# A change to a kernel

A Trainium2 kernel in raw Bass. Each change is traced through the code before it is run; then its result is given, and at the end why.

## The inputs

From the reference program:

~~~python
D_MODEL = 1024
BATCH = 1
SEQ = 512
DEPTH = 1
N_HEADS = 8
HEAD_DIM = 64
ATTN_WIDTH = N_HEADS * HEAD_DIM
IDX_HEADS = 4
IDX_DIM = 64
TOPK_MAX = 256
Q_BLOCK = 128
POOL_WINDOWS = (2, 4, 8, 16)
POOL_GROUPS = 4
POOL_GROUP_DIM = 128
POOL_WIDTH = POOL_GROUPS * POOL_GROUP_DIM
D_FF = 2816
CONV_WIDTH = 3
EPS = 1e-6
N_MOD = 6
IN_SIZES = (ATTN_WIDTH, ATTN_WIDTH, ATTN_WIDTH,
            IDX_HEADS * IDX_DIM, IDX_DIM, IDX_HEADS,
            POOL_WIDTH,
            D_MODEL, D_MODEL)
IN_TOTAL = sum(IN_SIZES)
kernel_name = "hybrid_dsa_pool_convffn_block"
_drawn_inputs = setup_inputs
def setup_inputs(seed: int = 0) -> dict:
    key = jax.random.key(seed)
    ks = jax.random.split(key, 20)
    f = jnp.float32
    D = D_MODEL
    nrm = lambda k, shape, fan: jax.random.normal(k, shape, f) * (fan ** -0.5)
    return {
        "x": jax.random.normal(ks[0], (BATCH, SEQ, D), f),
        "c": jax.random.normal(ks[1], (BATCH, D), f),
        "w_ada": nrm(ks[2], (DEPTH, D, N_MOD * D), D) * 0.5,
        "b_ada": jax.random.normal(ks[3], (DEPTH, N_MOD * D), f) * 0.02,
        "norm1_g": 1.0 + 0.05 * jax.random.normal(ks[4], (DEPTH, D), f),
        "w_in": nrm(ks[5], (DEPTH, D, IN_TOTAL), D),
        "q_norm_g": 1.0 + 0.05 * jax.random.normal(ks[6], (DEPTH, HEAD_DIM), f),
        "k_norm_g": 1.0 + 0.05 * jax.random.normal(ks[7], (DEPTH, HEAD_DIM), f),
        "w_attn_br": nrm(ks[8], (DEPTH, ATTN_WIDTH, D), ATTN_WIDTH),
        "w_pool_grp": nrm(ks[9], (DEPTH, POOL_GROUPS, POOL_GROUP_DIM, POOL_GROUP_DIM), POOL_GROUP_DIM),
        "pool_scale": 1.0 + 0.1 * jax.random.normal(ks[10], (DEPTH, POOL_WIDTH), f),
        "w_pool_br": nrm(ks[11], (DEPTH, POOL_WIDTH, D), POOL_WIDTH),
        "w_out": nrm(ks[12], (DEPTH, D, D), D),
        "norm2_g": 1.0 + 0.05 * jax.random.normal(ks[13], (DEPTH, D), f),
        "w_up": nrm(ks[14], (DEPTH, D, 2 * D_FF), D),
        "conv_w": nrm(ks[15], (DEPTH, CONV_WIDTH, 2 * D_FF), CONV_WIDTH),
        "conv_b": jax.random.normal(ks[16], (DEPTH, 2 * D_FF), f) * 0.02,
        "w_down": nrm(ks[17], (DEPTH, D_FF, D), D_FF),
    }
def setup_inputs(seed=0):
    import zlib
    import numpy as np
    out = dict(_drawn_inputs(seed))
    spreads = {}
    factors = {'norm1_g': 3.005,
     'q_norm_g': 8.0,
     'k_norm_g': 8.0,
     'pool_scale': 3.569,
     'norm2_g': 3.736,
     'conv_b': 8.0}
    for name, (base, spread) in spreads.items():
        noise = np.random.default_rng([zlib.crc32(name.encode()), seed]).standard_normal(out[name].shape)
        drawn = base * np.exp(spread * noise) if base else spread * noise
        out[name] = __import__('jax').numpy.asarray(drawn.astype(out[name].dtype))
    for name, factor in factors.items():
        out[name] = (out[name] * factor).astype(out[name].dtype)
    return out
~~~

## The kernel

This version passes the check below. Parts that the changes do not touch are left out, as marked.

~~~python
from contextlib import ExitStack
import concourse.bass as bass
from concourse import mybir
F32 = mybir.dt.float32
F32R = mybir.dt.float32r
ALU = mybir.AluOpType
ACT = mybir.ActivationFunctionType
AX_X = mybir.AxisListType.X
P = 128
S, D, FF = 512, 1024, 2816
H, HD = 8, 64
IH = 4
TOPK = 128
TAPS = 3
EPS = 1e-6
NT = S // P
# ... lines 17 to 23 stand in the diff
C_Q, C_K, C_V, C_QI, C_KI = 0, 512, 1024, 1536, 1792
C_U = C_KI + HD + IH
C_GA, C_GP = C_U + 512, C_U + 512 + D
V_ADA, V_NORM1, V_NORM2, V_POOL, V_Q, V_K, V_END = 0, 48, 56, 64, 68, 69, 70
BIG = 1e32
FUTURE = -3.0e38
TAKEN = -3.4e38
TAKEN_BELOW = -3.2e38
NSTAGE = 3
NRING = 3
NBANK = 3
def slope(h):
    return 2.0 ** (-8.0 * (h + 1) / H)
def offset(i):
    return i * (i + 1) // 2 * P
NPAIRS = offset(NT)
STEPS = NT * H
SLOTS = STEPS + 4
ORDER = (0, 3, 1, 2)
FILLERS = tuple((kind, m + n) for kind, m in (("gp", 2), ("pb", 0), ("gp", 4), ("pb", 2), ("gp", 6), ("pb", 4),
                                              ("pb", 6), ("ga", 0), ("ga", 2)) for n in range(2))
MC, WC = 480, NT * 2 * H
ROW_LOADS = 11
# ... lines 47 to 53 stand in the diff
    "qi": ("in", C_QI, KD, "dve", 2), "kw": ("in", C_KI, KD, "dve", 1), "q": ("in", C_Q, KD, "dve", 2),
    "u": ("in", C_U, KD, "act", 2), "v": ("in", C_V, KD, "act", 2), "k": ("in", C_K, KD, "act", 2),
    "gp": ("in", C_GP, KD, "act", 2), "ga": ("in", C_GA, KD, "act", 2), "pb": ("pb", 0, KA, "dve", 4),
    "ab": ("ab", 0, KA, "dve", 4), "wo": ("out", 0, KD, "dve", 2),
}
class Schedule:
    def __init__(self):
        self.items = []
        self.last_use = []
        self.open = {}
        self.units = []
        self.item_of = []
        self.unit = {}
        self.chunk = {}
        self.bank = []
        self.before = []
        self.drains = []
        self.mods = KD
    def mod(self, j, q):
        self.items.append(("mod", j, q))
        self.mods += 2
        self.last_use.append(("mod", self.mods))
    def stage(self, w, columns, k0, k1, chunks):
        self.items.append(("w", w, columns, k0, k1, chunks))
        self.last_use.append(None)
        return len(self.items) - 1
    def split(self, item, part, name=None):
        self.units.append((self.items[item][4] - self.items[item][3], part))
        self.item_of.append(item)
        self.last_use[item] = ("unit", len(self.units))
        if name is not None:
            self.unit[name] = len(self.units) - 1
    def opens(self, name, drain):
        n = len(self.chunk)
        banks = NBANK - 1 if name in FILLERS else NBANK
        b = (self.bank[-1] + 1) % banks if n else 0
        self.before.append(max((k for k in range(n) if self.bank[k] == b), default=None))
        self.bank.append(b)
        self.chunk[name] = n
        self.drains.append(drain)
    def product(self, kind, m):
        if kind == "mg":
            self.units.append((1, m))
            self.item_of.append(None)
            self.unit[kind, m] = len(self.units) - 1
# ... lines 99 to 105 left out
def schedule():
# ... lines 107 to 113 left out
    for n, name in enumerate(FILLERS):
# ... lines 115 to 139 left out
def build_layer(nc, x, c, w_ada, b_ada, norm1_g, w_in, q_norm_g, k_norm_g, w_attn_br, w_pool_grp, pool_scale,
                w_pool_br, w_out, norm2_g, w_up, conv_w, conv_b, w_down, out):
    sch = schedule()
    drained_count = []
    so_far = {"act": 0, "dve": 0}
    for who in sch.drains:
        so_far[who] += 1
        drained_count.append((who, so_far[who]))
# ... lines 148 to 157 left out
    with ExitStack() as ctx:
        at = [nc.sbuf_base + (-nc.sbuf_base) % 32]
        def place(name, shape, dt, where=None):
# ... lines 161 to 163 left out
            if where is None:
# ... lines 165 to 180 left out
        stat = place("stat", [P, 3, NT * 2 * H], F32)
        tstat = place("tstat", [P, 4, NT], F32)
        alibi = place("alibi", [P, NT * H], F32)
        wi = place("wi", [P, NT * IH], F32)
        top8 = place("top8", [P, NT, 8], F32)
        smax = place("smax", [P, STEPS], F32)
        sbias = place("sbias", [P, STEPS], F32)
        ssum = place("ssum", [P, STEPS], F32)
        sinv = place("sinv", [P, STEPS], F32)
        hT_at = at[0]
        hT = place("hT", [P, 2, KD, S], F32R)
# ... lines 192 to 204 left out
        qT = arena("qT", [P, 2, KA, S], F32R, 0)
        kT = arena("kT", [P, 2, KA, S], F32R, 16)
        vS = arena("vS", [P, NT, 2, H, HD], F32R, 32)
# ... lines 208 to 211 left out
        qiT = arena("qiT", [P, 2, 2, S], F32R, 64)
        kiT = arena("kiT", [P, 2, S], F32R, 72)
# ... lines 214 to 244 left out
        banks = [ctx.enter_context(nc.psum_tensor(f"bank{n}", [P, S], F32)) for n in range(8)]
        SC, PT, OB = banks[3:5], banks[5:7], banks[7]
        HEADS = (OB, banks[2])
        def sem(name):
            return ctx.enter_context(nc.semaphore(name))
# ... lines 250 to 263 left out
        drained = {"act": sem("drained_act"), "dve": sem("drained_dve")}
# ... lines 265 to 294 left out
        kn_ok = sem("kn_ok")
        k_hi = sem("k_hi")
        k_lo = sem("k_lo")
        part_hi = sem("part_hi")
        wi_t = sem("wi_t")
        wi_row = sem("wi_row")
        wi_ok = sem("wi_ok")
        i_dot = sem("i_dot")
        i_relu = sem("i_relu")
        i_sum = sem("i_sum")
        sel_ok = sem("sel_ok")
        v_t = sem("v_t")
        v_hi = sem("v_hi")
        v_lo = sem("v_lo")
        w_step = sem("w_step")
        w_ok = sem("w_ok")
        pad_ok = sem("pad_ok")
        p_ok = sem("p_ok")
        p_hi = sem("p_hi")
        p_lo = sem("p_lo")
        linear = sem("linear")
        score = sem("score")
        logit_ok = sem("logit_ok")
        bias_ok = sem("bias_ok")
        exp_ok = sem("exp_ok")
        prob_ok = sem("prob_ok")
        prob_t = sem("prob_t")
# ... lines 322 to 329 stand in the diff
        x2_sq = sem("x2_sq")
        x2_add = sem("x2_add")
        x2_sum = sem("x2_sum")
        y_tap = sem("y_tap")
        silu_ok = sem("silu_ok")
        g_ok = sem("g_ok")
        gu_hi = sem("gu_hi")
        gu_lo = sem("gu_lo")
        out_t = sem("out_t")
        out_ok = sem("out_ok")
        class Progress:
            def __init__(self, eng, step):
                self.eng, self.step, self.n, self.last = eng, step, {}, None
            def did(self, ins, signal=None):
                signal = self.step if signal is None else signal
                self.n[id(signal)] = self.n.get(id(signal), 0) + 1
                ins.then_inc(signal, 1)
                self.last = (signal, self.n[id(signal)])
                return self.last
            def settle(self, mark=None):
                signal, n = mark or self.last
                self.eng.wait_ge(signal, n)
        def bank(name):
            return banks[sch.bank[sch.chunk[name]]]
        def await_chunk(eng, name):
            eng.wait_ge(used, sch.unit[name] + 1)
        def await_drained(eng, name):
            who, n = drained_count[sch.chunk[name]]
            eng.wait_ge(drained[who], n)
        def await_bank(eng, name):
            before = sch.before[sch.chunk[name]]
            if before is not None:
                who, n = drained_count[before]
                eng.wait_ge(drained[who], n)
# ... lines 364 to 370 left out
        def unit_source(n):
            nk, part = sch.units[n]
            item = sch.item_of[n]
            if item is None:
# ... lines 375 to 385 left out
        def _(sp):
            def load_item(n):
                item = sch.items[n]
                if n >= NSTAGE:
                    kind, count = sch.last_use[n - NSTAGE]
                    sp.wait_ge({"mod": mod_sum, "unit": low}[kind], count)
# ... lines 392 to 426 left out
            for r, src in ((V_Q, q_norm_g), (V_K, k_norm_g)):
                for half in range(2):
                    sp.dma_start(rows[r:r + 1, 0, half * HD:(half + 1) * HD], src).then_inc(rows_in, 16)
# ... lines 430 to 440 left out
            for n, item in enumerate(sch.items):
                if item[:3] == ("w", "up", (3 * P, FF + 3 * P)):
                    sp.wait_ge(used, sch.unit["wo", KD - 1] + 1)
# ... lines 444 to 452 left out
        def _(pool):
# ... lines 454 to 466 left out
            pool.affine_select(out=halves[:, 0:1], in_=halves[:, 0:1], compare_op=ALU.is_gt, fill=0.0, base=HD,
                               pattern=[[0, 1]], channel_multiplier=-1).then_inc(consts, 1)
            pool.affine_select(out=halves[:, 1:2], in_=halves[:, 1:2], compare_op=ALU.is_ge, fill=0.0, base=-HD,
# ... lines 470 to 483 left out
            def window_sums(g):
                pool.wait_ge(drained["act"], drained_count[sch.chunk["u", g]][1])
# ... lines 486 to 491 left out
                while have < WINDOWS[g]:
                    if have > 1:
                        pool.wait_ge(w_step, adds[0])
                    dst = wsum[0] if src is not wsum[0] else wsum[1]
# ... lines 496 to 508 left out
            def k_low(m):
                pool.wait_ge(k_hi, m + 1)
                pool.tensor_tensor(kT[:, 1, m, :], kraw[:, m, :], kT[:, 0, m, :].bitcast(F32),
                                   ALU.subtract).then_inc(k_lo, 1)
            def through(name):
                low_parts(sch.unit[name] + 1)
            def mod_rows(j, q):
                item = sch.items.index(("mod", j, q))
                await_item(pool, item)
                if q == 0:
                    pool.wait_ge(used, sch.unit["mg", KA - 2] + 1)
# ... lines 520 to 552 left out
            for n, name in enumerate(FILLERS):
# ... lines 554 to 556 left out
            for m in range(1, KD - 1):
                low_parts(min(sch.unit["wo", m] + 3, sch.unit["wo", KD - 1] + 1))
# ... lines 559 to 564 left out
        def _(act):
            me = Progress(act, act_step)
            made = [0]
            def high_parts(upto):
                while made[0] < min(upto, len(sch.units)):
                    n = made[0]
                    if sch.item_of[n] is None:
# ... lines 572 to 577 left out
                    me.did(act.activation(unit_split(n, 0), unit_source(n), ACT.Copy), high)
                    made[0] += 1
            def chunk(name):
                await_chunk(act, name)
                high_parts(sch.unit[name] + 1 + NRING)
            def store_copy(m):
# ... lines 584 to 586 left out
                me.did(act.activation(ost[:, m % 2, :, :], PT[m % 2][:, :].rearrange("p (t f) -> p t f", t=NT),
                                      ACT.Copy), out_ok)
# ... lines 589 to 596 left out
            for k in range(KD):
                if k % 2 == 0:
                    act.wait_ge(x_t, k + 1)
                    me.did(act.activation(xT[:, k, :], (SC + PT)[k % 4][:, :], ACT.Copy), x_kept[0])
            act.wait_ge(mean_ok, 1)
            me.did(act.activation(tstat[:, 2, :], tstat[:, 1, :], ACT.Sqrt), root_ok)
            for half in range(2):
                act.wait_ge(mod_first, 1)
                me.did(act.activation(mrow[:, half * S:(half + 1) * S], banks[half][0:1, :], ACT.Copy), mod_row)
            high_parts(NRING)
            def h_high(which, shift):
                act.wait_ge(mod_ok, shift + (2 if shift == 0 else 1))
                for k in range(KD):
                    act.wait_ge(n_ok, which * KD + k + 1)
                    me.did(act.activation(hT[:, 0, k, :], nrm[:, k % 2, :], ACT.Identity,
                                          bias=mod[:, shift * KD + k:shift * KD + k + 1]), h_hi)
            h_high(0, 0)
            for m in range(2):
                chunk(("qi", m))
                me.did(act.activation(qiT[:, 0, m, :], bank(("qi", m))[:, :], ACT.Copy), part_hi)
            chunk(("kw", 0))
            b = bank(("kw", 0))
            me.did(act.activation(wiT[0:IH, :], b[HD:HD + IH, :], ACT.Copy), wi_row)
            me.did(act.activation(kiT[0:HD, 0, :], b[0:HD, :], ACT.Copy), part_hi)
            me.did(act.activation(kiT[HD:P, 0, :], b[0:HD, :], ACT.Copy), part_hi)
            def index_relu(n):
                i = n // IH + 1
                act.wait_ge(i_dot, n + 1)
                if n >= 2:
                    act.wait_ge(i_sum, n - 1)
                me.did(act.activation(relu[:, n % 2, 0:(i + 1) * P], SC[n % 2][:, 0:(i + 1) * P], ACT.Relu,
                                      scale=HD ** -0.5), i_relu)
# ... lines 629 to 632 left out
            for m in range(KA):
                for k in index_steps(m)[:3]:
                    index_relu(k)
                chunk(("q", m))
                squared(m, ("q", m))
                me.did(act.activation(qT[:, 0, m, :], bank(("q", m))[:, :], ACT.Copy, scale=qgain[:, 0:1]), part_hi)
                for k in index_steps(m)[3:]:
                    index_relu(k)
            def v_high(m):
                act.wait_ge(v_t, m + 1)
                me.did(act.activation(vS[:, :, 0, 2 * m:2 * m + 2, :],
                                      PT[m % 2][:, :].rearrange("p (t h d) -> p t h d", t=NT, h=2), ACT.Copy), v_hi)
            def v_raw(m):
                chunk(("v", m))
                if m >= 2:
                    act.wait_ge(v_t, m - 1)
                me.did(act.activation(vraw[:, m % 2, :], bank(("v", m))[:, :], ACT.Copy), drained["act"])
            def mixed(g):
                name = ("mg", g)
                chunk(name)
                me.did(act.activation(mix[:, 0, g, :], bank(name)[:, :], ACT.Copy,
                                      scale=vec[:, V_POOL + g:V_POOL + g + 1]), part_hi)
            def k_spread(m):
                src = stat[:, 2, :].rearrange("p (t h) -> p t h", h=2 * H)[:, :, H + 2 * m:H + 2 * m + 2]
                if m == 0:
                    act.wait_ge(qk_inv, 1)
                me.did(act.activation(kroot[:, m, :].rearrange("p (t h d) -> p t h d", t=NT, h=2),
                                      src.unsqueeze(3).to_broadcast([P, NT, 2, HD]), ACT.Copy), kroot_ok)
            def k_high(m):
                act.wait_ge(kn_ok, m + 1)
                me.did(act.activation(kT[:, 0, m, :], kraw[:, m, :], ACT.Copy), k_hi)
            def u_raw(g):
                chunk(("u", g))
                if g >= 2:
                    act.wait_ge(p_ok, g - 1)
                me.did(act.activation(u[g % 2][:, PAD:PAD + S], bank(("u", g))[:, :], ACT.Copy), drained["act"])
            def pooled_high(g):
                act.wait_ge(p_ok, g + 1)
                if g >= 2:
                    act.wait_ge(used, sch.unit["mg", g - 2] + 1)
                me.did(act.activation(pooled[g % 2][:, 0, :], pmean[g % 2][:, :], ACT.Copy), p_hi)
            def k_raw(m):
                chunk(("k", m))
                squared(KA + m, ("k", m))
                me.did(act.activation(kraw[:, m, :], bank(("k", m))[:, :], ACT.Copy), drained["act"])
            def pool_gate(m):
                chunk(("gp", m))
                me.did(act.activation(ypool[:, m, :], bank(("gp", m))[:, :], ACT.Tanh, scale=0.5), drained["act"])
# ... lines 681 to 704 left out
            me.did(act.activation(stat[:, 1, :], stat[:, 0, :], ACT.Sqrt), qk_root)
            for m in range(KA):
                k_spread(m)
            pool_gate(0)
            k_high(0)
            mixed(KA - 1)
            k_high(1)
            def alibi_terms(t):
                h, i = step_of(t)
                n = (i + 1) * P
                if t == 0:
                    act.wait_ge(sel_ok, NT - 1)
                if t >= 2:
                    act.wait_ge(exp_ok, t - 1)
                me.did(act.activation(logit[:, t % 2, 0:n], dsel[:, offset(i):offset(i + 1)], ACT.Copy,
                                      scale=alibi[:, i * H + h:i * H + h + 1]), linear)
            alibi_terms(0)
            k_high(2)
            k_high(3)
            pool_gate(1)
            def gate(n):
                chunk(("ga", n))
                if n == 0:
                    act.wait_ge(used, sch.unit["pb", KD - 1] + 1)
                if n >= 4:
# ... lines 730 to 739 stand in the diff
                    h, i = step_of(t)
                    n = (i + 1) * P
                    act.wait_ge(bias_ok, t + 1)
                    if t >= 2:
                        act.wait_ge(prob_t, t - 1)
                    r = i * 2 * H + h
                    me.did(act.activation(prob[:, t % 2, 0:n], logit[:, t % 2, 0:n], ACT.Exp,
                                          bias=sbias[:, t:t + 1], scale=stat[:, 2, r:r + 1],
                                          accum_out=ssum[:, t:t + 1]), exp_ok)
                if 2 <= t < STEPS + 2:
                    n = (step_of(t - 2)[1] + 1) * P
                    act.wait_ge(prob_t, t - 1)
                    if t >= 4:
                        act.wait_ge(pv_ok, t - 3)
                    me.did(act.activation(pT[:, t % 2, 0, 0:n], PT[t % 2][:, 0:n], ACT.Copy), pt_hi)
                if t and filler(t - 1)[1] == "low":
                    kind, m = filler(t - 1)[0]
                    if kind == "gp":
                        pool_gate(m)
                    if kind == "ga":
                        gate(m)
                    if kind == "pb":
                        chunk((kind, m))
            gate(3)
            def load_mid(n):
                j, q = divmod(n, KD // 2)
                if n == 0:
                    act.wait_ge(exp_ok, STEPS)
                if n == 1:
                    act.wait_ge(used, sch.unit["pb", KD - 1] + 1)
# ... lines 770 to 773 left out
            def merged_high(m):
                act.wait_ge(m_ok, m + 1)
                me.did(act.activation(merged[:, 0, m, :], msum[:, m % 2, :], ACT.Copy, scale=0.5), m_hi)
            load_mid(0)
            load_mid(1)
            for m in range(0, KD, 2):
                for n in (m, m + 1):
                    chunk(("ab", n))
# ... lines 782 to 787 left out
            for m in range(KD):
                chunk(("wo", m))
# ... lines 790 to 802 left out
            def last_tap(kind, m, y):
                col = m if kind == "ua" else KF + m
                chunk((kind, m))
# ... lines 806 to 808 left out
            def gu_high(m):
                act.wait_ge(g_ok, m + 1)
                me.did(act.activation(guT[:, 0, m, :], ya[:, m % 2, :], ACT.Copy), gu_hi)
# ... lines 812 to 821 left out
            for m in range(0, KD, 2):
                for n in range(sch.unit["dn", m] - 4, sch.unit["dn", m] + 2):
                    act.wait_ge(used, n + 1)
                    high_parts(n + 1 + NRING)
                    if m and n == sch.unit["dn", m] - 2:
# ... lines 827 to 831 left out
        def _(dve):
# ... lines 833 to 835 left out
            def vectors():
# ... lines 837 to 841 left out
                me.did(dve.tensor_scalar(qgain[:, :], vec[:, V_Q:V_Q + 1], HD ** -0.5, None, ALU.mult), vecs)
                dve.wait_ge(consts, 11)
                me.did(dve.reciprocal(invn[:, :], invn[:, :]))
            def mod_row_of(j, k):
                q, r = divmod(k, 2)
# ... lines 847 to 899 left out
            def norm(which, shift):
                dve.wait_ge(root_b, which + 1)
                me.settle()
                def low_part(k):
                    dve.wait_ge(h_hi, which * KD + k + 1)
                    me.did(dve.scalar_tensor_tensor(
                        out=hT[:, 1, k, :], in0=nrm[:, k % 2, :], scalar=mod[:, shift * KD + k:shift * KD + k + 1],
                        in1=hT[:, 0, k, :].bitcast(F32), op0=ALU.add, op1=ALU.subtract), h_lo)
                for k in range(KD):
                    if k >= 2:
                        dve.wait_ge(h_lo, which * KD + k - 1)
                    me.did(dve.scalar_tensor_tensor(out=nrm[:, k % 2, :], in0=xT[:, k, :], scalar=gs[:, which, k:k + 1],
                                                    in1=SC[0][:, :], op0=ALU.mult, op1=ALU.mult), n_ok)
# ... lines 913 to 916 left out
            for k in range(1, KD, 2):
                dve.wait_ge(x_t, k + 1)
                me.did(copy_of(xT[:, k, :], (SC + PT)[k % 4][:, :]), x_kept[1])
# ... lines 920 to 930 left out
            def low_of(out_ap, full, hi, signal):
                me.did(dve.tensor_tensor(out_ap, full, hi.bitcast(F32), ALU.subtract), signal)
            for m in range(2):
                dve.wait_ge(part_hi, m + 1)
                low_of(qiT[:, 1, m, :], bank(("qi", m))[:, :], qiT[:, 0, m, :], drained["dve"])
            dve.wait_ge(part_hi, 4)
            b = bank(("kw", 0))
            me.did(dve.tensor_tensor(kiT[HD:P, 1, :], b[0:HD, :], kiT[0:HD, 0, :].bitcast(F32), ALU.subtract))
            low_of(kiT[0:HD, 1, :], b[0:HD, :], kiT[0:HD, 0, :], drained["dve"])
# ... lines 940 to 943 left out
            def index_sum(n):
                i, h = n // IH + 1, n % IH
                acc = row_of(iscore, i)
                dve.wait_ge(i_relu, n + 1)
# ... lines 948 to 969 left out
            for n in range(KA):
                for k in index_steps(n)[:3]:
                    index_sum(k)
                dve.wait_ge(part_hi, 4 + n + 1)
                me.did(dve.scalar_tensor_tensor(out=qT[:, 1, n, :], in0=bank(("q", n))[:, :], scalar=qgain[:, 0:1],
                                                in1=qT[:, 0, n, :].bitcast(F32), op0=ALU.mult, op1=ALU.subtract),
                       drained["dve"])
                for k in index_steps(n)[3:]:
                    index_sum(k)
            def v_low(m):
                dve.wait_ge(v_hi, m + 1)
                low_of(vS[:, :, 1, 2 * m:2 * m + 2, :], PT[m % 2][:, :].rearrange("p (t h d) -> p t h d", t=NT, h=2),
                       vS[:, :, 0, 2 * m:2 * m + 2, :], v_lo)
            def mixed(g):
                dve.wait_ge(part_hi, 4 + KA + g + 1)
                me.did(dve.scalar_tensor_tensor(out=mix[:, 1, g, :], in0=bank(("mg", g))[:, :],
                                                scalar=vec[:, V_POOL + g:V_POOL + g + 1],
                                                in1=mix[:, 0, g, :].bitcast(F32),
                                                op0=ALU.mult, op1=ALU.subtract), drained["dve"])
# ... lines 989 to 1002 left out
            def k_normed(m):
                dve.wait_ge(kroot_t, m + 1)
                me.did(dve.scalar_tensor_tensor(out=kraw[:, m, :], in0=kraw[:, m, :], scalar=vec[:, V_K:V_K + 1],
                                                in1=(SC + PT)[m][:, :], op0=ALU.mult, op1=ALU.mult), kn_ok)
# ... lines 1007 to 1032 left out
            me.did(dve.tensor_scalar(stat[:, 0, :], OB[:, 0:NT * 2 * H], 1.0 / HD, EPS, ALU.mult, ALU.add), qk_mean)
            dve.wait_ge(qk_root, 1)
            me.did(dve.reciprocal(stat[:, 2, :], stat[:, 1, :]), qk_inv)
            for h in range(H):
                me.did(dve.tensor_scalar(alibi[:, :].rearrange("p (t h) -> p h t", h=H)[:, h, :],
                                         stat[:, 1, :].rearrange("p (t h) -> p h t", h=2 * H)[:, h, :],
                                         -slope(h), None, ALU.mult))
            k_normed(0)
            mixed(KA - 1)
            k_normed(1)
            k_normed(2)
            k_normed(3)
            for t in range(SLOTS):
                if t < STEPS:
                    h, i = step_of(t)
                    n = (i + 1) * P
                    dve.wait_ge(linear, t + 1)
                    dve.wait_ge(score, t + 1)
                    me.did(dve.tensor_tensor_reduce(logit[:, t % 2, 0:n], logit[:, t % 2, 0:n], SC[t % 2][:, 0:n],
                                                    1.0, TAKEN, ALU.add, ALU.max, smax[:, t:t + 1]), logit_ok)
                    me.settle()
                    r = i * 2 * H + h
                    me.did(dve.tensor_scalar(sbias[:, t:t + 1], smax[:, t:t + 1], stat[:, 2, r:r + 1], -1.0,
                                             ALU.mult, ALU.mult), bias_ok)
                if 1 <= t < STEPS + 1:
                    n = (step_of(t - 1)[1] + 1) * P
                    dve.wait_ge(exp_ok, t)
                    me.did(dve.reciprocal(sinv[:, t - 1:t], ssum[:, t - 1:t]))
                    me.settle()
                    me.did(dve.tensor_scalar(prob[:, (t - 1) % 2, 0:n], prob[:, (t - 1) % 2, 0:n],
                                             sinv[:, t - 1:t], None, ALU.mult), prob_ok)
                if 2 <= t < STEPS + 2:
# ... lines 1065 to 1074 stand in the diff
                    await_chunk(dve, name)
                    dve.wait_ge(drained["act"], drained_count[sch.chunk["gp", m]][1])
                    me.did(dve.scalar_tensor_tensor(out=ypool[:, m, :], in0=ypool[:, m, :], scalar=1.0,
                                                    in1=bank(name)[:, :], op0=ALU.add, op1=ALU.mult),
                           drained["dve"])
            mod_vector(2)
            def merged_low(m):
                dve.wait_ge(m_hi, m + 1)
                me.did(dve.scalar_tensor_tensor(out=merged[:, 1, m, :], in0=msum[:, m % 2, :], scalar=0.5,
                                                in1=merged[:, 0, m, :].bitcast(F32), op0=ALU.mult, op1=ALU.subtract),
                       m_lo)
            for m in range(KD):
                if m:
                    merged_low(m - 1)
                await_chunk(dve, ("ab", m))
                dve.wait_ge(drained["act"], drained_count[sch.chunk["ga", m]][1])
                if m >= 2:
                    dve.wait_ge(m_lo, m - 1)
                me.did(dve.scalar_tensor_tensor(out=msum[:, m % 2, :], in0=tga[:, m % 4, :], scalar=1.0,
                                                in1=bank(("ab", m))[:, :], op0=ALU.add, op1=ALU.mult), drained["dve"])
                me.settle()
                me.did(dve.tensor_tensor(msum[:, m % 2, :], msum[:, m % 2, :], ypool[:, m, :], ALU.add), m_ok)
                if m in (1, 3):
                    mod_rows(3, m // 2)
            merged_low(KD - 1)
            mod_rows(3, 2)
            for m in range(KD):
                await_chunk(dve, ("wo", m))
                me.did(dve.scalar_tensor_tensor(out=xT[:, m, :], in0=bank(("wo", m))[:, :],
                                                scalar=mod[:, 2 * KD + m:2 * KD + m + 1], in1=xT[:, m, :],
                                                op0=ALU.mult, op1=ALU.add), drained["dve"])
# ... lines 1106 to 1118 left out
            def first_taps(kind, m, y):
                col = m if kind == "ua" else KF + m
                dve.wait_ge(y_tap, 2 * m + (1 if kind == "ua" else 2))
                for back in (1, 2):
# ... lines 1123 to 1125 left out
                    me.did(dve.scalar_tensor_tensor(out=y[:, m % 2, back:], in0=bank((kind, m))[:, 0:S - back],
                                                    scalar=w, in1=y[:, m % 2, back:], op0=ALU.mult, op1=ALU.add),
                           drained["dve"] if back == 2 else None)
            def gu_low(m):
                dve.wait_ge(gu_hi, m + 1)
                low_of(guT[:, 1, m, :], ya[:, m % 2, :], guT[:, 0, m, :], gu_lo)
# ... lines 1132 to 1144 left out
            for m in range(KD):
                await_chunk(dve, ("dn", m))
                me.did(dve.scalar_tensor_tensor(out=xT[:, m, :], in0=bank(("dn", m))[:, :],
                                                scalar=mod[:, 5 * KD + m:5 * KD + m + 1], in1=xT[:, m, :],
                                                op0=ALU.mult, op1=ALU.add), drained["dve"])
        @block.tensor
        def _(pe):
            def high_products(n, out_bank, rhs, k0=0, first=True, ks=None):
                hi = unit_split(n, 0)
                pe.wait_ge(high, n + 1)
                for k in ks or range(sch.units[n][0]):
                    for part in range(2):
                        pe.matmul(out_bank[:, :], hi[:, k, :], rhs[:, part, k0 + k, :],
                                  start=first and k == 0 and part == 0, stop=False)
            def low_products(n, out_bank, rhs, k0=0, last=True, ks=None):
                nk = sch.units[n][0]
                lo = unit_split(n, 1)
                pe.wait_ge(low, n + 1)
                for k in ks or range(nk):
                    mm = pe.matmul(out_bank[:, :], lo[:, k, :], rhs[:, 0, k0 + k, :], start=False,
                                   stop=last and k == nk - 1)
                    if k == nk - 1:
                        mm.then_inc(used, 1)
            def product(name, rhs):
                await_bank(pe, name)
                high_products(sch.unit[name], bank(name), rhs)
                low_products(sch.unit[name], bank(name), rhs)
            def first_products(names, which, lag):
                for name in names:
                    await_bank(pe, name)
                    pe.wait_ge(high, sch.unit[name] + 1)
                for k in range(KD + lag):
                    if k < KD:
                        for part, made in enumerate((h_hi, h_lo)):
                            pe.wait_ge(made, which * KD + k + 1)
                            for name in names:
                                pe.matmul(bank(name)[:, :], unit_split(sch.unit[name], 0)[:, k, :], hT[:, part, k, :],
                                          start=k == 0 and part == 0, stop=False)
                    if k >= lag:
                        for name in names:
                            pe.wait_ge(low, sch.unit[name] + 1)
                            mm = pe.matmul(bank(name)[:, :], unit_split(sch.unit[name], 1)[:, k - lag, :],
                                           hT[:, 0, k - lag, :], start=False, stop=k == KD + lag - 1)
                            if k == KD + lag - 1:
                                mm.then_inc(used, 1)
# ... lines 1190 to 1193 left out
            for k in range(KD):
                if k >= 4:
                    pe.wait_ge(x_kept[k % 2], (k - 4) // 2 + 1)
                for t in range(NT):
                    mm = pe.transpose((SC + PT)[k % 4][:, t * P:(t + 1) * P], xn[:, t, k * P:(k + 1) * P],
                                      ident[:, :])
                mm.then_inc(x_t, 1)
            def spread_roots(which):
                pe.wait_ge(diag_ok, NT * (which + 1))
                for t in range(NT):
                    mm = pe.matmul(SC[0][:, t * P:(t + 1) * P], ones[:, :], diag[:, t, :], start=True, stop=True)
                mm.then_inc(root_b, 1)
# ... lines 1206 to 1208 left out
            def row_products(q, rows_q, out_banks):
                for k in (2 * q, 2 * q + 1):
                    for half in range(2):
                        mm = pe.matmul(out_banks[half][0:1, :], csil[:, k:k + 1],
                                       rows_q[:, k % 2, half * S:(half + 1) * S], start=k == 0, stop=k == KD - 1)
                if q == KD // 2 - 1:
                    mm.then_inc(mod_first, 1)
            def row_turn(row, out_bank, n):
                pe.wait_ge(mod_row, 2 * n)
                for k in range(KD):
                    mm = pe.matmul(out_bank[:, k:k + 1], row[:, k * P:(k + 1) * P], ones[0:1, 0:1],
                                   start=True, stop=True)
                mm.then_inc(mod_turn, 1)
            def mod_columns(j):
# ... lines 1223 to 1228 left out
                for k in range(KD):
                    mm = pe.matmul(out_bank[:, MC + k:MC + k + 1], macc[:, k * P:(k + 1) * P], ones[:, 0:1],
                                   start=True, stop=True)
                mm.then_inc(mod_col, 1)
            pe.wait_ge(x_kept[0], KD // 2)
            pe.wait_ge(c_silu, 1)
            pe.wait_ge(ada_in[0][0], 16)
            row_products(0, ada_first[0][0], banks[0:2])
            pe.wait_ge(rows_in, 16 * ROW_LOADS)
            pe.transpose(OB[:, 0:V_END], rows[0:V_END, 0, :], ident[0:V_END, 0:V_END])
            pe.transpose(OB[:, P:2 * P], rows[:, 1, :], ident[:, :])
            left = (TAPS + 1) * 2 * KF - P
            pe.transpose(OB[:, 2 * P:2 * P + left], rows[0:left, 2, :], ident[0:left, 0:left]).then_inc(rows_t, 1)
            spread_roots(0)
            for q in range(1, KD // 2):
                pe.wait_ge(ada_in[q][0], 16)
                row_products(q, ada_first[q][0], banks[0:2])
            mod_columns(1)
            row_turn(mrow, banks[2], 1)
            pe.wait_ge(mod_ok, 2)
            first_products((("qi", 0), ("qi", 1)), 0, 2)
            product(("kw", 0), hT)
            def wi_turn():
                pe.wait_ge(wi_row, 1)
                for t in range(NT):
                    mm = pe.transpose(OB[:, WC + t * IH:WC + (t + 1) * IH], wiT[0:IH, t * P:(t + 1) * P],
# ... lines 1255 to 1271 stand in the diff
                    pe.wait_ge(wi_ok, 1)
                for t in range(NT):
# ... lines 1274 to 1291 stand in the diff
                if m >= 2:
                    pe.wait_ge(v_lo, m - 1)
                for t in range(NT):
                    mm = pe.transpose(PT[m % 2][:, t * P:(t + 1) * P], vraw[:, m % 2, t * P:(t + 1) * P], ident[:, :])
                mm.then_inc(v_t, 1)
            def k_turn(m):
                pe.wait_ge(kroot_ok, m + 1)
                if m >= 2:
                    pe.wait_ge(v_lo, m + 1)
                for t in range(NT):
                    mm = pe.transpose((SC + PT)[m][:, t * P:(t + 1) * P], kroot[:, m, t * P:(t + 1) * P], ident[:, :])
                mm.then_inc(kroot_t, 1)
            def group(g):
                pe.wait_ge(p_lo, g + 1)
                product(("mg", g), pooled[g % 2][:, :, :].rearrange("p a (k n) -> p a k n", k=1))
            product(("u", 0), hT)
            squares(KA - 1)
            for g in range(1, KA):
                product(("u", g), hT)
            product(("v", 0), hT)
            for m in range(1, KA):
                product(("v", m), hT)
                v_turn(m - 1)
            product(("k", 0), hT)
            v_turn(KA - 1)
            for m in range(1, KA):
                group(m - 1)
                product(("k", m), hT)
                squares(KA + m - 1)
            await_bank(pe, ("gp", 0))
            high_products(sch.unit["gp", 0], bank(("gp", 0)), hT)
            squares(2 * KA - 1)
            low_products(sch.unit["gp", 0], bank(("gp", 0)), hT)
            group(KA - 1)
            k_turn(0)
            k_turn(1)
            await_bank(pe, ("gp", 1))
            high_products(sch.unit["gp", 1], bank(("gp", 1)), hT)
            k_turn(2)
# ... lines 1331 to 1349 stand in the diff
                    if t < 4:
                        pe.wait_ge(kn_ok, t + 1)
                    else:
                        pe.wait_ge(pt_lo, t - 3)
                    for j in range(i + 1):
                        mm = pe.transpose(PT[t % 2][:, j * P:(j + 1) * P], prob[:, t % 2, j * P:(j + 1) * P],
                                          ident[:, :])
                    mm.then_inc(prob_t, 1)
                if filler(t):
                    name, part = filler(t)
                    if part == "high":
                        await_bank(pe, name)
                    (high_products if part == "high" else low_products)(
                        sch.unit[name], bank(name), mix if name[0] == "pb" else hT)
# ... lines 1364 to 1385 stand in the diff
                if m + 4 < KD:
                    for n in (m + 4, m + 5):
                        product(("ga", n), hT)
            def token_squares(part):
                if part == 0:
                    pe.wait_ge(x2_add, KD - 2)
                    src = sqsum[:, :]
                else:
                    pe.wait_ge(x2_sq, KD)
                    src = sq2[:, (KD - 1) % 2, :]
                for t in range(NT):
                    mm = pe.matmul(OB[:, part * NT + t:part * NT + t + 1], src[:, t * P:(t + 1) * P], ones[:, 0:1],
                                   start=True, stop=True)
                mm.then_inc(x2_sum, 1)
            first = ("wo", 0)
            await_bank(pe, first)
            for ks in (range(KD - 1), range(KD - 1, KD)):
                pe.wait_ge(m_lo, ks.stop)
                high_products(sch.unit[first], bank(first), merged, ks=ks)
                low_products(sch.unit[first], bank(first), merged, ks=ks)
            for m in range(1, KD - 1):
                product(("wo", m), merged)
                if m == 1:
                    mod_columns(3)
            mod_columns(4)
            final = ("wo", KD - 1)
            await_bank(pe, final)
            high_products(sch.unit[final], bank(final), merged)
            token_squares(0)
            low_products(sch.unit[final], bank(final), merged)
            keep_clock(6, qT[:, 0, 0, 0:P], qT[:, 0, 1, :])
            token_squares(1)
            keep_clock(6, qT[:, 0, 0, 0:P], qT[:, 0, 1, :])
            spread_roots(1)
            keep_clock(6, qT[:, 0, 0, 0:P], qT[:, 0, 1, :])
            for m in range(KF):
                if m == 0:
                    first_products((("ua", 0), ("ub", 0)), 1, 0)
                else:
                    product(("ua", m), hT)
                    product(("ub", m), hT)
                if m == 4 + KD:
                    mod_columns(5)
            def out_turn(m):
                pe.wait_ge(drained["dve"], drained_count[sch.chunk["dn", m]][1])
                if m >= 2:
                    pe.wait_ge(out_ok, m - 1)
                for t in range(NT):
                    mm = pe.transpose(PT[m % 2][:, t * P:(t + 1) * P], xT[:, m, t * P:(t + 1) * P], ident[:, :])
                mm.then_inc(out_t, 1)
            for m in range(0, KD, 2):
                n = sch.unit["dn", m] - 4
                for k0 in range(0, KF, KD):
                    pe.wait_ge(gu_lo, min(k0 + KD, KF))
                    for half in range(2):
                        if k0 == 0:
                            await_bank(pe, ("dn", m + half))
                        high_products(n, bank(("dn", m + half)), guT, k0, k0 == 0)
                        low_products(n, bank(("dn", m + half)), guT, k0, k0 + KD >= KF)
# ... lines 1445 to 1471 left out
~~~

## The check

Each version is built for the chip and then run in the instruction-level simulator with its race detector on. The run must end, and the outputs must be finite and agree with the reference within bounds. A version can fail by a data race, a semaphore race, a deadlock, NaN or inf, wrong values, a read of memory that it has not written, or a refusal by the build. The simulator fills memory that was never written with NaN and refuses most reads of bytes that still belong to an earlier tile.

## Change 1, to the kernel above

~~~diff
--- before.py
+++ after.py
@@ -17,7 +17,6 @@
 KD = D // P
 KA = H * HD // P
 KF = FF // P
-NPAIR = H // 2
 WINDOWS = (2, 4, 8, 16)
 PAD = 16
 WU = KD * P
@@ -47,7 +46,11 @@
 def index_steps(n):
     return range(IH * (n - 1), IH * n) if n else ()
 def step_of(t):
-    return t // NT ^ 1, ORDER[t % NT]
+    pair, r = divmod(t, 2 * NT)
+    return 2 * pair + r % 2, ORDER[r // 2]
+def finished(t):
+    pair, e = divmod(t - 2 * NT - 2, 2 * NT)
+    return (pair, e) if pair >= 0 and e < 2 else None
 def filler(t):
     return FILLERS[t // 2], "low" if t % 2 else "high"
 SOURCES = {
@@ -322,8 +325,8 @@
         pt_hi = sem("pt_hi")
         pt_lo = sem("pt_lo")
         pv_ok = sem("pv_ok")
-        pair_hi = sem("pair_hi")
-        pair_lo = sem("pair_lo")
+        head_hi = sem("head_hi")
+        head_lo = sem("head_lo")
         m_ok = sem("m_ok")
         m_hi = sem("m_hi")
         m_lo = sem("m_lo")
@@ -730,10 +733,10 @@
                     act.wait_ge(m_ok, n - 3)
                 me.did(act.activation(tga[:, n % 4, :], bank(("ga", n))[:, :], ACT.Tanh, scale=0.5), drained["act"])
             for t in range(SLOTS):
-                if t >= 11 and t % (2 * NT) == 3:
-                    m = t // (2 * NT) - 1
-                    act.wait_ge(pv_ok, 2 * NT * (m + 1))
-                    me.did(act.activation(qT[:, 0, m, :], HEADS[m % 2][:, :], ACT.Copy), pair_hi)
+                if finished(t) is not None:
+                    m, e = finished(t)
+                    act.wait_ge(pv_ok, t - 3)
+                    me.did(act.activation(qT[e * HD:(e + 1) * HD, 0, m, :], HEADS[e][0:HD, :], ACT.Copy), head_hi)
                 if t < STEPS:
                     if t + 1 < STEPS:
                         alibi_terms(t + 1)
@@ -1065,10 +1068,11 @@
                     n = (step_of(t - 2)[1] + 1) * P
                     dve.wait_ge(pt_hi, t - 1)
                     low_of(pT[:, t % 2, 1, 0:n], PT[t % 2][:, 0:n], pT[:, t % 2, 0, 0:n], pt_lo)
-                if t >= 11 and t % (2 * NT) == 3:
-                    m = t // (2 * NT) - 1
-                    dve.wait_ge(pair_hi, m + 1)
-                    low_of(qT[:, 1, m, :], HEADS[m % 2][:, :], qT[:, 0, m, :], pair_lo)
+                if finished(t) is not None:
+                    m, e = finished(t)
+                    r = slice(e * HD, (e + 1) * HD)
+                    dve.wait_ge(head_hi, 2 * m + e + 1)
+                    low_of(qT[r, 1, m, :], HEADS[e][0:HD, :], qT[r, 0, m, :], head_lo)
                 if t and filler(t - 1)[1] == "low" and filler(t - 1)[0][0] == "pb":
                     name = filler(t - 1)[0]
                     m = name[1]
@@ -1255,17 +1259,19 @@
                                       ident[0:IH, 0:IH])
                 mm.then_inc(wi_t, 1)
             THREE = ((0, 0), (0, 1), (1, 0))
-            def index_dot(n):
+            def index_dots(n):
                 i, h = n // IH + 1, n % IH
                 if n == 0:
                     await_drained(pe, ("kw", 0))
-                if n >= 2:
-                    pe.wait_ge(i_relu, n - 1)
-                r = slice((h % 2) * HD, (h % 2 + 1) * HD)
+                else:
+                    pe.wait_ge(i_relu, n)
                 for a, b in THREE:
-                    mm = pe.matmul(SC[n % 2][:, 0:(i + 1) * P], qiT[r, a, h // 2, i * P:(i + 1) * P],
-                                   kiT[r, b, 0:(i + 1) * P], start=(a, b) == (0, 0), stop=a == 1)
-                mm.then_inc(i_dot, 1)
+                    for e in range(2):
+                        r = slice(e * HD, (e + 1) * HD)
+                        mm = pe.matmul(SC[e][:, 0:(i + 1) * P], qiT[r, a, h // 2, i * P:(i + 1) * P],
+                                       kiT[r, b, 0:(i + 1) * P], start=(a, b) == (0, 0), stop=a == 1)
+                        if a == 1:
+                            mm.then_inc(i_dot, 1)
             def squares(n):
                 pe.wait_ge(sq_ok, n + 1)
                 if n == 0:
@@ -1274,18 +1280,16 @@
                     mm = pe.matmul(OB[:, t * 2 * H + 2 * n:t * 2 * H + 2 * n + 2], sq[:, n % 2, t * P:(t + 1) * P],
                                    halves[:, :], start=True, stop=True)
                 mm.then_inc(sq_used, 1)
-            def halves_of(products, name, steps):
-                for n in range(2):
-                    products(sch.unit[name], bank(name), hT, ks=range(n * KD // 2, (n + 1) * KD // 2))
-                    index_dot(steps[n])
             for n in range(KA):
                 if n == 0:
                     product(("q", n), hT)
                     wi_turn()
                 else:
                     await_bank(pe, ("q", n))
-                    halves_of(high_products, ("q", n), index_steps(n)[:2])
-                    halves_of(low_products, ("q", n), index_steps(n)[2:])
+                    high_products(sch.unit["q", n], bank(("q", n)), hT)
+                    index_dots(index_steps(n)[0])
+                    low_products(sch.unit["q", n], bank(("q", n)), hT)
+                    index_dots(index_steps(n)[2])
                     squares(n - 1)
             def v_turn(m):
                 pe.wait_ge(drained["act"], drained_count[sch.chunk["v", m]][1])
@@ -1331,19 +1335,21 @@
             k_turn(3)
             low_products(sch.unit["gp", 1], bank(("gp", 1)), hT)
             for t in range(SLOTS):
-                if t < STEPS:
+                if t < STEPS and t % 2 == 0:
                     h, i = step_of(t)
-                    r = slice((h % 2) * HD, (h % 2 + 1) * HD)
                     if t % (2 * NT) == 0:
                         pe.wait_ge(k_lo, h // 2 + 1)
-                    if t < 2:
-                        pe.wait_ge(kn_ok, t + 1)
+                    if t == 0:
+                        pe.wait_ge(kn_ok, 2)
                     else:
-                        pe.wait_ge(logit_ok, t - 1)
+                        pe.wait_ge(logit_ok, t)
                     for a, b in THREE:
-                        mm = pe.matmul(SC[t % 2][:, 0:(i + 1) * P], qT[r, a, h // 2, i * P:(i + 1) * P],
-                                       kT[r, b, h // 2, 0:(i + 1) * P], start=(a, b) == (0, 0), stop=a == 1)
-                    mm.then_inc(score, 1)
+                        for e in range(2):
+                            r = slice(e * HD, (e + 1) * HD)
+                            mm = pe.matmul(SC[e][:, 0:(i + 1) * P], qT[r, a, h // 2, i * P:(i + 1) * P],
+                                           kT[r, b, h // 2, 0:(i + 1) * P], start=(a, b) == (0, 0), stop=a == 1)
+                            if a == 1:
+                                mm.then_inc(score, 1)
                 if 2 <= t < STEPS + 2:
                     i = step_of(t - 2)[1]
                     pe.wait_ge(prob_ok, t - 1)
@@ -1364,22 +1370,19 @@
                 if 3 <= t < STEPS + 3:
                     h, i = step_of(t - 3)
                     pe.wait_ge(pt_lo, t - 2)
-                    pair, m = h // 2, P if h % 2 else HD
-                    if (t - 3) % (2 * NT) == 0:
-                        if pair == 1:
-                            who, n = drained_count[max(k for k in range(sch.chunk[FILLERS[0]]) if sch.bank[k] == 2)]
-                            pe.wait_ge(drained[who], n)
-                        if pair > 1:
-                            pe.wait_ge(pair_lo, pair - 1)
+                    if t - 3 == 1:
+                        who, n = drained_count[max(k for k in range(sch.chunk[FILLERS[0]]) if sch.bank[k] == 2)]
+                        pe.wait_ge(drained[who], n)
+                    if (t - 3) % (2 * NT) < 2 and h >= 2:
+                        pe.wait_ge(head_lo, h - 1)
                     for j in range(i + 1):
                         for a, b in THREE:
-                            v = vS[:, j, a, 2 * pair:2 * pair + 2, :].rearrange("p h d -> p (h d)")
-                            mm = pe.matmul(HEADS[pair % 2][0:m, i * P:(i + 1) * P], v[:, 0:m],
+                            mm = pe.matmul(HEADS[h % 2][0:HD, i * P:(i + 1) * P], vS[:, j, a, h, :],
                                            pT[:, (t - 1) % 2, b, j * P:(j + 1) * P],
                                            start=j == 0 and (a, b) == (0, 0), stop=j == i and a == 1)
                     mm.then_inc(pv_ok, 1)
             mod_columns(2)
-            pe.wait_ge(pair_lo, NPAIR)
+            pe.wait_ge(head_lo, H)
             for m in range(0, KD, 2):
                 for n in (m, m + 1):
                     product(("ab", n), qT)
~~~

### Trace

1. The diff, hunk by hunk.
 - `NPAIR` goes.
 - `step_of` now alternates the two heads of a pair, and `finished(t)` is new.
 - Semaphores `pair_hi/lo` become `head_hi/lo`.
 - ACT copies `HEADS[e][0:HD]` into half of `qT[:,0,m]`. DVE does the same for the low part.
 - `index_dots` issues two index heads into SC[0] and SC[1], and `halves_of` goes.
 - Scores are issued in pairs on even slots.
 - PV writes `HEADS[h % 2][0:HD]`, with new waits. The final wait becomes `head_lo, H`.

2. Index map. STEPS=32 and SLOTS=36.
 - t=0,1 give heads 0,1 with i=0. t=2,3 give i=3. t=6,7 give i=2. t=8 gives head 2. t=31 gives head 7 with i=2.
 - All 32 (head, i) pairs appear once. An even t always has an even head, and t+1 is its partner with the same i.
 - `finished`: t=10,11 give (0,0),(0,1), then 18,19, 26,27 and 34,35 give (3,0),(3,1). That makes eight heads, all below 36.

3. Index dots. `index_steps(1)` is 0..3, so the calls are index_dots(0) and (2), then 4, 6, 8, 10.
 - With n=2, h//2=1 and e selects heads 2 and 3. ACT's `SC[n % 2]` reads SC[0] for 2 and SC[1] for 3, which matches.
 - Each e has one a==1 trip, so `i_dot` rises by 2 per call, in order.
 - Is the overwrite guarded? `i_relu >= n` means relus 0..n-1 finished, so both banks are free.

4. Does that deadlock?
 - ACT at m=1 does relus 0,1,2 before `chunk(("q", 1))`. Relu 2 needs i_dot 3, from index_dots(2), which follows low_products(q,1).
 - That needs `low`, fed by high parts that `chunk(("q",0))` already made through unit+1+NRING. It does not need ACT's q chunk.
 - index_dots(2) needs relus 0 and 1, which come first. Relu 2 needs i_sum 1, which DVE gives.
 - index_dots(4) needs relu 3. ACT does that after q1, whose products PE has issued. The last trip, index_dots(10), needs relu 9, which is among ACT's first three at m=3. No cycle.

5. Row tiles: e=0 uses rows 0-63 and e=1 rows 64-127. The Trainium skill's PSUM page warns that different row tiles must not write one bank together. Here e=0 always writes SC[0] and e=1 SC[1]. The interleaved accumulation groups lie in different banks, so one `start` does not clear the other's written bits.

6. Scores.
 - At t=0 `kn_ok >= 2` frees SC[0] and SC[1] from k_normed(0) and (1). k_lo is awaited at t=0,8,16,24.
 - At t=2 `logit_ok >= 2` covers both readers. At t=16 the wait is 16, and at t=30 it is 30.
 - DVE reads SC[t%2] after `score >= t+1`. The increments come as e=0 then e=1, so t=8 gets 9 and t=9 gets 10. There are 32 in all.
 - Can PE slot 10 stall? It needs logit 9, the first thing in DVE slot 9. That needs DVE slot 8 complete. Slot 8 needs pt_hi 7, from ACT slot 8 after prob_t 7, which PE issued in slot 8. No cycle.

7. Buffers by t. `logit` reuse waits exp_ok t-1. `prob` waits prob_t t-1. PT waits pt_lo t-3, or kn_ok 3 and 4 for slots 2 and 3. `pT` waits pv_ok t-3. All but `kn_ok` count steps, not heads, so the new order leaves them exact.

8. PV.
 - vS[:, j, a, h, :] is [128,64], written before attention, and the output is partitions 0..63. Regions of i are finished one after another, and a later start clears only bits, not data.
 - banks[2] is first written at slot 4 (step 1). The wait at `t - 3 == 1` names the last pre-filler chunk of bank 2, and such chunks drain before the ACT and DVE slot loops. Fillers use `NBANK - 1` banks, 0 and 1. No overlap there.

9. Head evacuation.
 - Head 0 ends at step 6, PV slot 9, pv_ok=7. ACT at t=10 waits 7. Head 1 has pv_ok=8 at slot 10, and t=11 waits 8. At t=34 the wait is 31, for step 30. At t=35 it is 32.
 - ACT overwrites qT half e of pair m. All scores of pair m were issued before those PVs on the in-order PE, so that read is over.
 - DVE waits head_hi 2m+e+1: 1, 2, ..., 8.
 - Reuse: slot 11 (h=2) waits head_lo 1 and slot 12 (h=3) waits 2. Slots 27 and 28 wait 5 and 6. These name the previous user of each bank.
 - Cycle? Slot 12 needs DVE slot 11, then ACT slot 11, then pv_ok 8 from PE slot 10, plus prob_t 10 from PE slot 11. No cycle.

10. Operands. For e=1 ACT reads PSUM partitions 0-63 and writes SBUF 64-127, and lane-shifted output already exists in the kiT copy. DVE takes one PSUM input at 0 and one SBUF input at 64. The Vector page's quadrant hang needs two SBUF inputs, and the skill describes a refusal only for differing SBUF starts. Both are legal as far as stated.

11. Tail. After slot 35 PE runs `mod_columns(2)` before `pe.wait_ge(head_lo, H)`.
 - Its `out_bank` is chosen in lines left out.
 - Formerly the late evacuation was of banks[2] only. Now head 6 sits in OB until ACT and DVE slot 34, while PE's last PV waits only for pt_lo 32, from DVE slot 33.
 - If out_bank were OB, columns 480..487 would race with that read. With SC or PT it is harmless. The printed lines do not decide it, so the suspicion stays open.
 - The `ab` products come after head_lo 8, so both qT and banks[2] are ready.

12. Weighing. Every printed count and bank closes. The riskiest new access is the reuse and reading of HEADS, closed by `pe.wait_ge(head_lo, h - 1)` and `act.wait_ge(pv_ok, t - 3)`. The residual doubt is the unseen bank of `mod_columns(2)`, which would show as a data race. The forecast is a pass, with that reservation.

Verdict before the run: it passes the check (chance of passing: 62 in 100).

### Result

The version passed the check. It also gave the right result on a Trainium2 chip.

## Why change 1 passed

A near version deadlocked:

~~~text
DeadlockException: Deadlock detected!
simulate(): machine quiescent with 8 timeline(s) still parked — deadlock:
  Core 0: ACT is stuck at I-1484 (Activation, kernel.py:740): pv_ok (Sem190) is 32 and must be >= 33. Everything found on this core that adds to it has run; PE I-5198 (Matmult, kernel.py:1381) is the last in program order.
  Core 0: SP is stuck at I-210 (DMACopy, kernel.py:410): low (Sem126) is 45 and must be >= 49. PL I-565 (TensorTensor, kernel.py:484) would add 1, but comes 1 instruction after I-564, where PL is stuck; 85 more instructions would add to it.
[cut]
~~~

From that version to this one:

~~~diff
--- before.py
+++ after.py
@@ -18,5 +18,4 @@
 KA = H * HD // P
 KF = FF // P
-NPAIR = H // 2
 WINDOWS = (2, 4, 8, 16)
 PAD = 16
@@ -737,5 +736,5 @@
                 if finished(t) is not None:
                     m, e = finished(t)
-                    act.wait_ge(pv_ok, t - 2)
+                    act.wait_ge(pv_ok, t - 3)
                     me.did(act.activation(qT[e * HD:(e + 1) * HD, 0, m, :], HEADS[e][0:HD, :], ACT.Copy), head_hi)
                 if t < STEPS:
~~~

The easiest place to break is the ACT evacuation of a finished head, `act.wait_ge(pv_ok, t - 3)`. From the code, `finished(t)` holds at t=10, 11, 18, 19, 26, 27, 34, 35. Head e of pair m ends at step t-4 (step 6 at t=10), so `pv_ok` is t-3 when its last product is complete: 7 at t=10, 31 at t=34, 32 at t=35. That is the exact count, and it is always reachable.

PE runs PV only under `if 3 <= t < STEPS + 3`, once per step, so `pv_ok` ends at 32. The near version waited for `t - 2`, which is 33 at t=35. The message says this directly: ACT has `pv_ok` at 32, "must be >= 33", and everything found that adds to it has run. At t=34 that version asked for 32, which PE slot 34 supplies, so only the last evacuation is unsatisfiable. SP, stuck on `low`, is likely downstream of ACT.

The rule, from code and message: a wait must not exceed the total increments. In the other direction, reuse of `HEADS[h % 2]` is held by `pe.wait_ge(head_lo, h - 1)` on the first PV step of each head from 2 on, which names the previous head in that bank.

The trace in hindsight. The forecast was right. Step 9 decided it: it derived the waits 31 at t=34 and 32 at t=35 from the PV steps, the very count the near version missed by one. Step 11 rested on a left-out line, the `out_bank` of `mod_columns(2)`; the pass under the race detector settles that no race was found there, without showing which bank it is. Step 8's claim that earlier chunks drain before the slot loops rests partly on left-out lines, as does the supply of `low` in step 4; the completed run settles that neither stalls. The chip's right result supports step 10's operands.

To carry over. When evacuation moves from once per pair to once per head, compute each semaphore wait at the first and last trip against the producer's total increments, and check that the value names exactly the last product of the buffer being read.
